# A change to a kernel

A Trainium2 kernel in raw Bass. Each change is traced through the code before it is run; then its result is given, and at the end why.

## The inputs

From the reference program:

~~~python
D_MODEL = 2048
BATCH = 1
SEQ = 512
DEPTH = 1
SB_HEADS = 8
SB_HEAD_DIM = 128
SB_WIDTH = SB_HEADS * SB_HEAD_DIM
SB_BLOCK = 128
HG_HEADS = 8
HG_KEY_DIM = 128
HG_VAL_DIM = 128
HG_K_WIDTH = HG_HEADS * HG_KEY_DIM
HG_V_WIDTH = HG_HEADS * HG_VAL_DIM
HG_CHUNK = 64
IN_COLS = 3 * SB_WIDTH + 2 * HG_K_WIDTH + 2 * HG_V_WIDTH + 2 * D_MODEL
D_FF = 5632
CONV_WIDTH = 3
EPS = 1e-6
kernel_name = "hybrid_stickbreaking_hgrn2_convffn"
_drawn_inputs = setup_inputs
def setup_inputs(seed: int = 0) -> dict:
    key = jax.random.key(seed)
    ks = jax.random.split(key, 16)
    f32 = jnp.float32
    nrm = lambda k, shape, s: jax.random.normal(k, shape, f32) * s
    return {
        "x": nrm(ks[0], (BATCH, SEQ, D_MODEL), 1.0),
        "g_mix": 1.0 + nrm(ks[1], (DEPTH, D_MODEL), 0.02),
        "w_in": nrm(ks[2], (DEPTH, D_MODEL, IN_COLS), D_MODEL ** -0.5),
        "g_q": 1.0 + nrm(ks[3], (DEPTH, SB_HEAD_DIM), 0.02),
        "g_k": 1.0 + nrm(ks[4], (DEPTH, SB_HEAD_DIM), 0.02),
        "lb_logits": nrm(ks[5], (DEPTH + 1, HG_K_WIDTH), 0.5),
        "g_hg_out": 1.0 + nrm(ks[6], (DEPTH, HG_VAL_DIM), 0.02),
        "p_a": nrm(ks[7], (DEPTH, SB_WIDTH, D_MODEL), SB_WIDTH ** -0.5),
        "p_b": nrm(ks[8], (DEPTH, HG_V_WIDTH, D_MODEL), HG_V_WIDTH ** -0.5),
        "w_o": nrm(ks[9], (DEPTH, D_MODEL, D_MODEL), D_MODEL ** -0.5),
        "g_ffn": 1.0 + nrm(ks[10], (DEPTH, D_MODEL), 0.02),
        "w_up": nrm(ks[11], (DEPTH, D_MODEL, 2 * D_FF), D_MODEL ** -0.5),
        "conv_w": nrm(ks[12], (DEPTH, CONV_WIDTH, 2 * D_FF), CONV_WIDTH ** -0.5),
        "conv_b": nrm(ks[13], (DEPTH, 2 * D_FF), 0.02),
        "w_down": nrm(ks[14], (DEPTH, D_FF, D_MODEL), D_FF ** -0.5),
    }
def setup_inputs(seed=0):
    import zlib
    import numpy as np
    out = dict(_drawn_inputs(seed))
    spreads = {}
    factors = {'g_mix': 4.102,
     'g_q': 28.393,
     'g_k': 26.674,
     'lb_logits': 2.908,
     'g_hg_out': 8.0,
     'g_ffn': 13.263,
     'conv_b': 13.085}
    for name, (base, spread) in spreads.items():
        noise = np.random.default_rng([zlib.crc32(name.encode()), seed]).standard_normal(out[name].shape)
        drawn = base * np.exp(spread * noise) if base else spread * noise
        out[name] = __import__('jax').numpy.asarray(drawn.astype(out[name].dtype))
    for name, factor in factors.items():
        out[name] = (out[name] * factor).astype(out[name].dtype)
    return out
~~~

## The kernel

This version passes the check below. Parts that the changes do not touch are left out, as marked.

~~~python
import numpy as np
import concourse.bass as bass
from concourse import mybir
F32 = mybir.dt.float32
F32R = mybir.dt.float32r
I32 = mybir.dt.int32
ALU = mybir.AluOpType
ACT = mybir.ActivationFunctionType
P = 128
SEQ = 512
DM = 2048
KT = DM // P
HEADS = 8
FF = 5632
FT = FF // P
# ... lines 16 to 23 left out
LEVELS = 7
HEAD_UNITS = 22
HEAD_TILES = 11
HEADS_PER_BODY = 2
BODY1 = HEADS_PER_BODY * HEAD_UNITS
UNITS1 = HEADS * HEAD_UNITS
# ... lines 30 to 50 stand in the diff
            (A22, T4, 2, 0), (S1, T1, 2, 1), (S3, T3, 3, 0)]
DVE_STEPS4 = 7
TILES2 = HEADS * HEAD_TILES
TILES3 = TILES2 + 2 * KT
ROW = [0, 512, 896, 1152, 1280]
P_MIX, P_FFN, P_CONV = 0, KT, 2 * KT
# ... lines 57 to 60 left out
NPAR = P_GQ + 3
EXP_LN_SET, SIGMOID_SET = 6, 2
DVE_STEPS1, ACT_STEPS1 = 110, 18
class Steps:
    def __init__(self, eng, sem):
        self.eng, self.sem, self.base, self.n = eng, sem, 0, 0
# ... lines 67 to 69 left out
    def wait(self, back=0):
        self.eng.wait_ge(self.sem, self.base + (self.n - back))
def build_program(nc, x_t, wstream, wslots, params, out_t):
    gates_dram = nc.dram_tensor("gates_scratch", (KT, 2, P, SEQ), F32, kind="Internal").ap()
    base = (nc.sbuf_base + 63) // 64 * 64
    T = SEQ * 4
    def sb(name, cols, at, dt=F32):
        return nc.alloc_sbuf_tensor_at(name, [P, cols], dt, offset=base + at)
# ... lines 78 to 81 left out
    R2 = R1 + 2 * KT * T
# ... lines 83 to 94 left out
    NZ = ROW[4]
# ... lines 96 to 100 left out
    at = R3 + 12 * NZ
    S = sb("S", NB * SEQ, at)
# ... lines 103 to 117 left out
    c0 = R4 + 12 * T
# ... lines 119 to 125 left out
    c1 = c0 + 24 * P + 4 * LEVELS * 64
# ... lines 127 to 129 left out
    w4_lo = [sb(f"w4_lo{j}", WC, a, F32R) for j, a in enumerate(ring_at)]
    w4_hi = [sb(f"w4_hi{j}", WC, a + 4 * WC, F32R) for j, a in enumerate(ring_at)]
# ... lines 132 to 138 left out
    t_raw = sb("t_raw", 4 * HALF, c0)
    assert c0 + 2 * T <= c1
    s_at = [R1 + 28 * K, R1 + 60 * K, R4 - 4 * T, R4 - 2 * T] + [R4 + 2 * T * j for j in range(4)]
    s_hi = [sb(f"s_hi{j}", SEQ, a, F32R) for j, a in enumerate(s_at)]
    s_raw = [sb(f"s_raw{j}", SEQ, a + T) for j, a in enumerate(s_at)]
    s_lo = [sb(f"s_lo{j}", SEQ, a + T, F32R) for j, a in enumerate(s_at)]
# ... lines 145 to 152 stand in the diff
    ones = sb("ones", P, c0)
    c0 += 4 * P
    par = sb("par", NPAR, c0)
    c0 = (c0 + 4 * NPAR + 31) // 32 * 32
    lb = sb("lb", 4 * HEADS, c0)
    c0 += 16 * HEADS
    gq_s = sb("gq_s", 1, c0)
    wait_cell = sb("wait_cell", 1, c0 + 32)
# ... lines 161 to 163 left out
    bank = [nc.alloc_psum_tensor(f"bank{j}", [P, SEQ], F32) for j in range(8)]
    Z = bank[2:6]
    misc_a, misc_b = bank[6], bank[7]
    BANKS2, BANKS3 = [2, 3, 4, 5], [6, 7]
    sem = nc.alloc_semaphore
# ... lines 169 to 177 left out
    sumsq_ready, rms_sum, rms_ms, rms_rs, rms_step = (
        sem(n) for n in ("sumsq_ready", "rms_sum", "rms_ms", "rms_rs", "rms_step"))
# ... lines 180 to 189 left out
    yb_ready = sem("yb_ready")
    gate_stored = [sem(f"gate_stored{j}") for j in range(2)]
    y_hi_ready, y_ready = sem("y_hi_ready"), sem("y_ready")
    gate_in = [sem(f"gate_in{j}") for j in range(2)]
    gate_sig, m_raw_ready, m_hi_ready, m_ready = (
        sem("gate_sig"), sem("m_raw_ready"), sem("m_hi_ready"), sem("m_ready"))
    xr_in = [sem(f"xr_in{j}") for j in range(2)]
    h_stored = [sem(f"h_stored{j}") for j in range(2)]
    h_sq_ready, v_raw_ready, t_step, t_ready, v_hi_ready, v_ready = (
        sem("h_sq_ready"), sem("v_raw_ready"), sem("t_step"), sem("t_ready"), sem("v_hi_ready"), sem("v_ready"))
    w4_in = [sem(f"w4_in{j}") for j in range(RING)]
    w4_step, w4_sums, w4_hi_ready, w4_ready, slot_done = (
        sem("w4_step"), sem("w4_sums"), sem("w4_hi_ready"), sem("w4_ready"), sem("slot_done"))
    p1_ready, up_out, first_out, a_ready, dve4_step = (
        sem("p1_ready"), sem("up_out"), sem("first_out"), sem("a_ready"), sem("dve4_step"))
    pad_ready, conv_start, conv_ready, silu_ready = (
# ... lines 206 to 226 stand in the diff
            return bass.AP(tensor=a.tensor, offset=a.offset, ap=[list(a.ap[0]), [SEQ + P, NB], [1, P]])
        return bass.AP(tensor=a.tensor, offset=a.offset + m,
                       ap=[list(a.ap[0]), [SEQ + P, NB], [2 * m, 64 // m], [1, m]])
    def halves(t, m, c=SEQ):
        return t[:, 0:c].rearrange("p (g two r) -> p g two r", two=2, r=m)
    LEVEL_AT = {0: (0, 0), 1: (0, 256), 2: (1, 0), 3: (1, 256), 4: (0, 0), 5: (0, 256), 6: (1, 0)}
    ROUND = [(0, 1, 2, 3), (4, 5, 6)]
    with nc.Block() as block:
        @block.sync
        def _(sp_):
            def load_unit(n, slot):
                sp_.dma_start(w_raw[slot][:, :], wstream[n, :, :]
                              if isinstance(n, int) else wstream[bass.ds(n, 1), :, :]
                              .rearrange("o p c -> (o p) c")).then_inc(w_in_slot[slot], 16)
# ... lines 241 to 261 left out
        def _(pool):
# ... lines 263 to 294 left out
            with pool.Fori(0, HEADS) as h:
                for k in range(4):
                    j, which = k % 2, k // 2
# ... lines 298 to 316 left out
            with pool.Fori(0, KT // 2 - 1) as r:
                for j in range(2):
                    pool.wait_ge(tile_out, r * 2 + (2 + TILES3 + j + 1))
                    pool.dma_start(cols(out_t, r * 2 + j), hb[j][:, :]).then_inc(h_stored[j], 16)
                    pool.dma_start(xr[j][:, :], cols(x_t, r * 2 + (j + 2))).then_inc(xr_in[j], 16)
            for j in range(2):
                c = KT - 2 + j
                pool.wait_ge(tile_out, 2 + TILES3 + c + 1)
# ... lines 325 to 341 stand in the diff
            def split_hi(n, slot, arrived):
                act.wait_ge(w_in_slot[slot], arrived)
                act.wait_ge(unit_done, n + 1)
                act.activation(w_hi[slot][:, :], w_raw[slot][:, :], ACT.Copy).then_inc(w_hi_ready, 1)
# ... lines 346 to 473 left out
            with act.Fori(0, KT // 2) as i:
                for c in range(2):
                    for p in range(2):
# ... lines 477 to 480 left out
                        if p == 1:
                            act.wait_ge(m_raw_ready, i * 2 + (c + 1))
                            act.activation(cols(m_hi, i * 2 + c), cols(m_raw, i * 2 + c),
                                           ACT.Copy).then_inc(m_hi_ready, 1)
            def tile3(c):
                i = c // 2
                act.wait_ge(tile_out, 2 + TILES3 + c + 1)
                if c % 2 == 0 and i >= 3:
                    act.wait_ge(v_ready, i - 2)
                at_ = SEQ * (1 - c % 2)
                act.activation(v_raw[i % 3][:, at_:at_ + SEQ], hb[c % 2][:, :], ACT.Copy,
                               scale=col(par, P_FFN + c)).then_inc(v_raw_ready, 1)
                act.activation(sq[:, :], hb[c % 2][:, :], ACT.Square).then_inc(h_sq_ready, 1)
            def hi_kp(i):
# ... lines 495 to 508 stand in the diff
                    split_ahead(START3, i, 4, p)
                    if p == 0 and 0 < i < 6:
                        hi_kp(i - 1)
                    if p % 2 == 1:
                        tile3(2 * i + p // 2)
            split_ahead(START3, KP - 1, 4, 0)
# ... lines 515 to 620 stand in the diff
            def split_lo(n, slot):
                dve.wait_ge(w_hi_ready, n + 1)
                dve.tensor_tensor(w_lo[slot][:, :], w_raw[slot][:, :], w_hi[slot][:, :].bitcast(F32),
# ... lines 624 to 632 left out
            dve.sem_inc(tile_out, 2)
# ... lines 634 to 894 left out
            def tile3(c):
                j, i = c % 2, c // 2
                done = START3 + 2 * c + 2 if i < KP - 1 else START4 - 1 + j
# ... lines 898 to 907 left out
            def t_sums(i):
                v = v_raw[i % 3]
                dve.wait_ge(v_raw_ready, 2 * i + 2)
                if i > 0:
                    dve.wait_ge(v_ready, i)
# ... lines 913 to 918 left out
            def lo_kp(i):
                dve.wait_ge(v_hi_ready, i + 1)
                dve.tensor_tensor(part(v_lo[i], 0, 3), part(v_raw[i % 3], 0, 3), part(v_hi[i], 0, 3).bitcast(F32),
                                  ALU.subtract)
                dve.tensor_tensor(part(v_lo[i], 3, 4), t_raw[:, :], part(v_hi[i], 3, 4).bitcast(F32),
# ... lines 924 to 934 stand in the diff
                                  blocks(w, 0).unsqueeze(1).broadcast_to((P, 2, P)),
                                  blocks(w, A22, 2).rearrange("p (a c) -> p a c", a=2),
                                  ALU.add).then_inc(w4_step, 1)
                dve.wait_ge(w4_step, u * 2 + 1)
# ... lines 939 to 949 stand in the diff
                for p in range(4):
                    split_ahead(START3, i, 4, p)
# ... lines 952 to 954 left out
                        lo_kp(i - 1)
                    if p == 3 and i < 6:
# ... lines 957 to 1011 stand in the diff
                    ins.then_inc(dve4_step, 1)
                elif which == 0:
# ... lines 1014 to 1110 stand in the diff
            def three(out, slot, kk, hi, lo, first, last):
                wh = w_hi[slot][:, kk * P:(kk + 1) * P]
                wl = w_lo[slot][:, kk * P:(kk + 1) * P]
                nc.tensor.matmul(out, wh, hi, start=first, stop=False)
                nc.tensor.matmul(out, wh, lo, start=False, stop=False)
                return nc.tensor.matmul(out, wl, hi, start=False, stop=last)
            def unit(n, slot, b, hi, lo, k0, first, last, ready=None, step=None, halfway=None):
                pe.wait_ge(w_ready, n + 1)
                for kk in range(UK):
                    if ready is not None and kk % step == 0:
                        pe.wait_ge(ready, (k0 + kk) // step + 1)
                    ins = three(bank[b][:, :], slot, kk, cols(hi, k0 + kk), cols(lo, k0 + kk),
# ... lines 1123 to 1125 left out
                ins.then_inc(unit_done, 1)
# ... lines 1127 to 1131 left out
            def to_tokens():
                for b in range(NB):
                    ins = nc.tensor.transpose(misc_b[:, b * P:(b + 1) * P], v_in[:, b * P:(b + 1) * P], ident[:, :])
                ins.then_inc(vt_done, 1)
            def mix(out):
                for b in range(NB):
                    ins = nc.tensor.matmul(out[:, b * P:SEQ], v_tok[:, b * P:(b + 1) * P],
# ... lines 1139 to 1228 left out
            def unit3(i, p, c, half):
                if half == 0:
                    pe.wait_ge(tile_out, i * 2 + (TILES3 + c + 1))
                pe.wait_ge(m_ready, UK * (half + 1))
                unit(i * 4 + (START3 + p), p, BANKS3[c], m_hi, m_lo, UK * half, half == 0, half == 1)
            with pe.Fori(0, KP - 1) as i:
                for p in range(4):
# ... lines 1236 to 1294 stand in the diff
def weight_stream(w_in, p_a, p_b, w_o):
    s = np.empty((START4, P, UC), np.float32)
# ... lines 1297 to 1299 left out
        order = [h, H + h, 2 * H + h, 4 * H + h, 3 * H + h, 5 * H + h, 6 * H + h,
                 7 * H + 2 * h, 7 * H + 2 * h + 1, 7 * H + KT + 2 * h, 7 * H + KT + 2 * h + 1]
# ... lines 1302 to 1305 left out
    s[START3:START4] = column_tiles(w_o).reshape(UNITS3, P, UC)
    s[START4 - 3], s[START4 - 2] = s[START4 - 2].copy(), s[START4 - 3].copy()
    return s
def slot_stream(w_up, w_down):
    s = np.empty((SLOTS, P, SC), np.float32)
# ... lines 1311 to 1323 stand in the diff
def kernel(x, g_mix, w_in, g_q, g_k, lb_logits, g_hg_out, p_a, p_b, w_o, g_ffn, w_up, conv_w, conv_b, w_down):
    import concourse.bacc as bacc
    from concourse.bass_utils import run_bass_kernel_spmd
    f = lambda a: np.asarray(a)
    x, g_mix, w_in, g_q, g_k, lb_logits, g_hg_out, p_a, p_b, w_o, g_ffn, w_up, conv_w, conv_b, w_down = map(
# ... lines 1329 to 1341 left out
    out = nc.dram_tensor("out_t", (P, KT * SEQ), F32, kind="ExternalOutput").ap()
# ... lines 1343 to 1345 left out
~~~

## The check

Each version is built for the chip and then run in the instruction-level simulator with its race detector on. The run must end, and the outputs must be finite and agree with the reference within bounds. A version can fail by a data race, a semaphore race, a deadlock, NaN or inf, wrong values, a read of memory that it has not written, or a refusal by the build. The simulator fills memory that was never written with NaN and refuses most reads of bytes that still belong to an earlier tile.

## Change 1, to the kernel above

~~~diff
--- before.py
+++ after.py
@@ -30,21 +30,42 @@
 UNITS2 = 2 * KT
 UNITS3 = 2 * KT
 GROUP = 4
-GROUPS = FT // GROUP
 START2 = UNITS1
 START3 = START2 + UNITS2
 START4 = START3 + UNITS3
 HALF = SEQ // 2
 KP = KT // 2
+CYCLE = KP + GROUP
 RING = 6
 SC = 4 * P
 WC = 7 * P
-CYCLE = KP + GROUP
-FIRST = GROUP * KP
-BODY = 2 * GROUP * CYCLE
-BODIES = (GROUPS - 1) // 2
-TAIL = FIRST + BODIES * BODY
-SLOTS = TAIL + KT
+GROUPS_F = [[0, 1]] + [list(range(4 * g + 2, 4 * g + 6)) for g in range(10)] + [[FT - 2, FT - 1]]
+STAGES, END_STAGES, END = 2, 8, 168
+def feed_forward_slots():
+    def down(g, cs):
+        nonlocal d
+        d += len(cs)
+        return ("down", [(c, d - len(cs) + j) for j, c in enumerate(cs)], GROUPS_F[g])
+    slots, d = [], 0
+    for f in range(FT):
+        slots += [("up", f, kp) for kp in range(KP)]
+        if 2 <= f < 6:
+            slots += [down(0, range(4 * (f - 2) + 2 * j, 4 * (f - 2) + 2 * j + 2)) for j in range(2)]
+        elif f >= 6:
+            slots += [down((f - 2) // 4, [4 * ((f - 2) % 4) + j]) for j in range(4)]
+    slots += [down(10, [c]) for c in range(8, 12)]
+    slots += [down(11, [c, c + 1]) for c in list(range(12, KT, 2)) + list(range(0, 12, 2))]
+    return slots + [down(10, [c]) for c in range(12, KT)]
+TABLE = feed_forward_slots()
+SLOTS = len(TABLE)
+LOOP0, BODY, LOOPS = 56, 96, 4
+LOOP_END = LOOP0 + LOOPS * BODY
+UPS = [sum(t[0] == "up" for t in TABLE[:n]) for n in range(SLOTS + 1)]
+START_F = [TABLE.index(("up", f, 0)) for f in range(FT)]
+assert SLOTS == 528 and TABLE[LOOP0] == ("up", 6, 0) and TABLE[LOOP_END] == ("up", 38, 0)
+DOWNS = sorted((d, c) for t in TABLE if t[0] == "down" for c, d in t[1])
+assert END == min(d for t in TABLE[START_F[-1] + CYCLE:] for c, d in t[1])
+assert [d for d, c in DOWNS] == list(range(len(GROUPS_F) * KT))
 S4, A12, A22, A11, S1, S3, S2 = range(7)
 B21, B22, B11, T1, T3, T2, T4 = range(7)
 PRODUCTS = [(A11, B11, 0, 0), (S2, T2, 0, 1), (A12, B21, 1, 0), (S4, B22, 1, 1),
@@ -145,8 +166,9 @@
     PAD = 2
     a_pad = [sb("a_gate", SEQ + PAD, tile[8]), sb("a_val", SEQ + PAD, tile[8] + T + 32)]
     y_gate, y_val = sb("y_gate", SEQ, tile[10] + 64), sb("y_val", SEQ, tile[11] + 64)
-    stage = [sb(f"stage{j}", SEQ, c0 + 64 + T * j) for j in range(2)]
-    assert c0 + 64 + 2 * T <= c1
+    stage = [sb(f"stage{j}", SEQ, c0 + 64 + T * j) for j in range(STAGES)]
+    assert c0 + 64 + STAGES * T <= c1
+    stage_end = [sb(f"stage_end{j}", SEQ, R2 + T * j) for j in range(END_STAGES)]
     u_sum, v_sum, g_sum = sb("u_sum", HALF, 28 * K), sb("v_sum", HALF, 29 * K), sb("g_sum", SEQ, 30 * K)
     r_tok4 = sb("r_tok4", SEQ, 46 * K)
     c0 = c1
@@ -206,21 +228,38 @@
         sem("pad_ready"), sem("conv_start"), sem("conv_ready"), sem("silu_ready"))
     s_raw_ready, s_hi_ready, s_ready = sem("s_raw_ready"), sem("s_hi_ready"), sem("s_ready")
     down_out = sem("down_out")
-    added = [sem(f"added{j}") for j in range(2)]
+    added = [sem(f"added{j}") for j in range(STAGES + END_STAGES)]
     stage_free = sem("stage_free")
     act_step, dve_step = sem("act_step"), sem("dve_step")
     def cols(t, j, n=SEQ):
         return t[:, bass.ds(j * n, n)] if not isinstance(j, int) else t[:, j * n:(j + 1) * n]
     def col(t, j):
         return t[:, bass.ds(j, 1)] if not isinstance(j, int) else t[:, j:j + 1]
-    def slot(i, c):
-        at_ = FIRST + c
-        up = (c < 0 or c % CYCLE < KP) and (not isinstance(i, int) or FIRST + i * BODY + c < TAIL)
-        return i * BODY + at_, at_ % RING, i * (BODY // RING) + (at_ // RING + 1), up
-    def up_before(i, c):
-        return i * (2 * GROUP * KP) + (FIRST + (c if c < 0 else c // CYCLE * KP + c % CYCLE))
-    def exists(i, c):
-        return not isinstance(i, int) or FIRST + i * BODY + c < SLOTS
+    def place(n):
+        if isinstance(n, int):
+            return n, n % RING, n // RING + 1
+        i, c = n
+        at_ = LOOP0 + c
+        return i * BODY + at_, at_ % RING, i * (BODY // RING) + (at_ // RING + 1)
+    def entry(n):
+        return TABLE[n] if isinstance(n, int) else TABLE[LOOP0 + n[1]]
+    def later(n, k):
+        return n + k if isinstance(n, int) else (n[0], n[1] + k)
+    def is_up(n):
+        return entry(n)[0] == "up"
+    def exists(n):
+        return not isinstance(n, int) or n < SLOTS
+    def ups_before(n):
+        return UPS[n] if isinstance(n, int) else n[0] * (UPS[LOOP0 + BODY] - UPS[LOOP0]) + UPS[LOOP0 + n[1]]
+    def group_of(n, f):
+        return f if isinstance(n, int) else n[0] * 8 + f
+    def stage_of(d):
+        if d < END:
+            return stage[d % STAGES], added[d % STAGES], 16 * (d // STAGES + 1)
+        j = (d - END) % END_STAGES
+        return stage_end[j], added[STAGES + j], 16 * ((d - END) // END_STAGES + 1)
+    def down_of(n, d):
+        return d if isinstance(n, int) else n[0] * 32 + d
     def diagonal(m):
         a = S[:, 0:1]
         if m == 0:
@@ -325,17 +364,20 @@
                 pool.dma_start(cols(out_t, c), hb[j][:, :]).then_inc(h_stored[j], 16)
             for j in range(2):
                 pool.wait_ge(h_stored[j], 16 * KT // 2)
-            pool.sem_inc(stage_free, 2)
-            for d in range(GROUPS * KT):
-                c = d % KT
+            pool.sem_inc(stage_free, STAGES)
+            seen = 0
+            for d, c in DOWNS:
+                buf, done, _ = stage_of(d)
                 pool.wait_ge(down_out, GROUP + d + 1)
-                pool.dma_start(out_t[:, c * SEQ:(c + 1) * SEQ], stage[d % 2][:, :],
-                               accum_op=ALU.add).then_inc(added[d % 2], 16)
-                if d > 0:
-                    pool.wait_ge(added[(d - 1) % 2], 16 * ((d - 1) // 2 + 1))
+                pool.dma_start(out_t[:, c * SEQ:(c + 1) * SEQ], buf[:, :], accum_op=ALU.add).then_inc(done, 16)
+                while seen < (d if d < END else d - END_STAGES + 2):
+                    _, done, value = stage_of(seen)
+                    pool.wait_ge(done, value)
                     pool.sem_inc(stage_free, 1)
-            for j in range(2):
-                pool.wait_ge(added[j], 16 * GROUPS * KT // 2)
+                    seen += 1
+            for d in range(seen, len(DOWNS)):
+                _, done, value = stage_of(d)
+                pool.wait_ge(done, value)
         @block.scalar
         def _(act):
             steps = Steps(act, act_step)
@@ -495,14 +537,14 @@
                 act.wait_ge(t_ready, i + 1)
                 act.activation(v_hi[i][:, 0:3 * HALF], v_raw[i % 3][:, 0:3 * HALF], ACT.Copy)
                 act.activation(v_hi[i][:, 3 * HALF:VC], t_raw[:, :], ACT.Copy).then_inc(v_hi_ready, 1)
-            def hi_slot(i, c):
-                if exists(i, c):
-                    n, ring, loads, up = slot(i, c)
-                    if up:
-                        act.wait_ge(w4_sums, up_before(i, c) + 1)
+            def hi_slot(n):
+                if exists(n):
+                    at_, ring, loads = place(n)
+                    if is_up(n):
+                        act.wait_ge(w4_sums, ups_before(n) + 1)
                     else:
                         act.wait_ge(w4_in[ring], loads * 16)
-                    width = WC if up else SC
+                    width = WC if is_up(n) else SC
                     act.activation(w4_hi[ring][:, 0:width], w4_raw[ring][:, 0:width], ACT.Copy).then_inc(w4_hi_ready, 1)
             for i in range(KP - 1):
                 for p in range(4):
@@ -515,106 +557,116 @@
             split_ahead(START3, KP - 1, 4, 1)
             act.wait_ge(unit_done, WSLOTS + START4 - 2)
             hi_kp(5)
-            hi_slot(0, -FIRST)
+            hi_slot(0)
             hi_kp(6)
-            hi_slot(0, 1 - FIRST)
+            hi_slot(1)
             tile3(KT - 2)
-            hi_slot(0, 2 - FIRST)
-            def p1_copy(i, fl):
-                act.wait_ge(slot_done, i * BODY + (FIRST + (fl * KP if fl < 0 else fl * CYCLE) + KP))
-                f = fl + GROUP
-                if fl >= 0:
-                    act.wait_ge(first_out, 2)
-                    act.wait_ge(up_out, i * (2 * GROUP) + (f - 2))
+            hi_slot(2)
+            def p1_copy(n, f):
+                act.wait_ge(slot_done, place(n)[0] - n_since(n, f))
+                if f > 1:
+                    act.wait_ge(first_out, 1)
+                    act.wait_ge(up_out, group_of(n, f - 1))
                 elif f > 0:
-                    act.wait_ge((first_out, up_out)[f % 2], (f + 1) // 2)
-                b0 = 4 * (f % 2) if fl < 0 else 0
+                    act.wait_ge(up_out, 1)
+                b0 = 4 * (f == 1)
                 act.activation(g_sum[:, 0:HALF], bank[b0][:, 0:HALF], ACT.Copy).then_inc(p1_ready, 1)
-            def conv_term(i, fl, which):
-                f = i * (2 * GROUP) + (fl + GROUP)
-                act.wait_ge(a_ready, f * 2 + (which + 1))
-                if not isinstance(f, int) or f > 0:
-                    act.wait_ge(s_raw_ready, f)
-                at_ = f * 4 + (P_CONV + 4 * FT * which)
+            def n_since(n, f):
+                return (n if isinstance(n, int) else LOOP0 + n[1]) - (START_F[f] + KP)
+            def conv_term(n, f, which):
+                fn = group_of(n, f)
+                act.wait_ge(a_ready, fn * 2 + (which + 1))
+                if f > 0:
+                    act.wait_ge(s_raw_ready, fn)
+                at_ = fn * 4 + (P_CONV + 4 * FT * which)
                 act.activation((y_gate, y_val)[which][:, :], a_pad[which][:, PAD:PAD + SEQ], ACT.Identity,
                                scale=col(par, at_ + 2), bias=col(par, at_ + 3)).then_inc(conv_start, 1)
-            def silu(i, fl):
-                act.wait_ge(conv_ready, i * (2 * GROUP) + (fl + GROUP + 1))
+            def silu(n, f):
+                act.wait_ge(conv_ready, group_of(n, f + 1))
                 act.activation(y_gate[:, :], y_gate[:, :], ACT.Silu).then_inc(silu_ready, 1)
-            def s_high(i, fl):
-                act.wait_ge(s_raw_ready, i * (2 * GROUP) + (fl + GROUP + 1))
-                k = (fl + GROUP) % 8
-                act.activation(s_hi[k][:, :], s_raw[k][:, :], ACT.Copy).then_inc(s_hi_ready, 1)
-            def take_down(i, c):
-                fl, ci = c // CYCLE, c % CYCLE - KP
-                if isinstance(i, int) and FIRST + i * BODY + c >= TAIL:
-                    d = FIRST + i * BODY + c - TAIL + (GROUPS - 1) * KT
+            def s_high(n, f):
+                act.wait_ge(s_raw_ready, group_of(n, f + 1))
+                act.activation(s_hi[f % 8][:, :], s_raw[f % 8][:, :], ACT.Copy).then_inc(s_hi_ready, 1)
+            def take_down(n):
+                act.wait_ge(slot_done, place(n)[0] + 1)
+                for c, d in entry(n)[1]:
+                    if d < END:
+                        act.wait_ge(stage_free, down_of(n, d + 1))
+                    elif d >= END + END_STAGES:
+                        act.wait_ge(stage_free, STAGES + d - END_STAGES + 1)
+                    act.activation(stage_of(d)[0][:, :], bank[GROUP + d % GROUP][:, :], ACT.Copy).then_inc(down_out, 1)
+            act.sem_inc(down_out, GROUP)
+            def position(n):
+                hi_slot(later(n, 3))
+                at_ = n if isinstance(n, int) else LOOP0 + n[1]
+                kind = TABLE[at_]
+                if kind[0] == "down":
+                    f = max(g for g in range(FT) if START_F[g] <= at_)
+                    q = at_ - START_F[f]
                 else:
-                    d = i * (8 * GROUP) + (GROUP * fl + ci)
-                j, b = (c % 2, 4 + c % 4)
-                act.wait_ge(slot_done, i * BODY + (FIRST + c + 1))
-                act.wait_ge(stage_free, d + 1)
-                act.activation(stage[j][:, :], bank[b][:, :], ACT.Copy).then_inc(down_out, 1)
-            act.sem_inc(down_out, GROUP)
-            for c in range(-FIRST, 0):
-                hi_slot(0, c + 3)
-                if c == -FIRST:
+                    f, q = kind[1], kind[2]
+                if at_ == 0:
                     tile3(KT - 1)
-                if c == 2 - FIRST:
+                if at_ == 2:
                     act.wait_ge(unit_done, WSLOTS + START4)
                     hi_kp(7)
-                if c == 6 - FIRST:
+                if at_ == 6:
                     inv_sqrt_start(rms_ms, 2, rms_rs)
-                fl, q = c // KP, c % KP
-                if fl > -GROUP:
+                if f in (1, 2) and q < KP:
                     if q == 0:
-                        p1_copy(0, fl - 1)
+                        p1_copy(n, f - 1)
                     if q == 2:
-                        if fl == 1 - GROUP:
+                        if f == 1:
                             for j in range(2):
                                 act.wait_ge(h_stored[j], 16 * KT // 2)
-                        conv_term(0, fl - 1, 0)
+                        conv_term(n, f - 1, 0)
                     if q == 3:
-                        conv_term(0, fl - 1, 1)
+                        conv_term(n, f - 1, 1)
                     if q == 4:
-                        silu(0, fl - 1)
+                        silu(n, f - 1)
                     if q == 7:
-                        s_high(0, fl - 1)
-            p1_copy(0, -1)
-            conv_term(0, -1, 0)
-            conv_term(0, -1, 1)
-            def body4(i):
+                        s_high(n, f - 1)
+                if f > 2:
+                    if q == 1:
+                        silu(n, f - 1)
+                    if q == 6:
+                        s_high(n, f - 1)
+                if 2 <= f < 6:
+                    if q == KP:
+                        p1_copy(n, f)
+                    if q == KP + 1:
+                        take_down(later(n, -1))
+                        conv_term(n, f, 0)
+                        conv_term(n, f, 1)
+                        take_down(n)
+                if 6 <= f < FT - 1:
+                    if q > KP:
+                        take_down(later(n, -1))
+                    if q == KP:
+                        p1_copy(n, f)
+                    if q == KP + 2:
+                        conv_term(n, f, 0)
+                    if q == KP + 3:
+                        conv_term(n, f, 1)
+                        take_down(n)
+                if f == FT - 1:
+                    if q == KP:
+                        p1_copy(n, f)
+                        conv_term(n, f, 0)
+                        conv_term(n, f, 1)
+                        silu(n, f)
+                    if q > KP:
+                        take_down(later(n, -1))
+                    if q == KP + 2:
+                        s_high(n, f)
+            for n in range(LOOP0):
+                position(n)
+            with act.Fori(0, LOOPS) as i:
                 for c in range(BODY):
-                    fl, q = divmod(c, CYCLE)
-                    hi_slot(i, c + 3)
-                    if q > KP:
-                        take_down(i, c - 1)
-                    if q == 1:
-                        silu(i, fl - 1)
-                    if q == 6:
-                        s_high(i, fl - 1)
-                    if q == KP:
-                        p1_copy(i, fl)
-                    if isinstance(i, int) and fl == 2 * GROUP - 1:
-                        if q == KP:
-                            conv_term(i, fl, 0)
-                            conv_term(i, fl, 1)
-                            silu(i, fl)
-                        if q == KP + 2:
-                            s_high(i, fl)
-                    else:
-                        if q == KP + 2:
-                            conv_term(i, fl, 0)
-                        if q == KP + 3:
-                            conv_term(i, fl, 1)
-                            take_down(i, c)
-            with act.Fori(0, BODIES - 1) as i:
-                body4(i)
-            body4(BODIES - 1)
-            for c in range(BODY, BODY + KT):
-                hi_slot(BODIES - 1, c + 3)
-                take_down(BODIES - 1, c - 1)
-            take_down(BODIES - 1, BODY + KT - 1)
+                    position((i, c))
+            for n in range(LOOP_END, SLOTS):
+                position(n)
+            take_down(SLOTS - 1)
         @block.vector
         def _(dve):
             steps = Steps(dve, dve_step)
@@ -924,11 +976,11 @@
                                   ALU.subtract).then_inc(v_ready, 1)
             def blocks(t, j, n=1):
                 return t[:, j * P:(j + n) * P]
-            def sums(i, c):
-                if not exists(i, c) or not slot(i, c)[3]:
+            def sums(n):
+                if not exists(n) or not is_up(n):
                     return
-                n, ring, loads, up = slot(i, c)
-                u = up_before(i, c)
+                at_, ring, loads = place(n)
+                u = ups_before(n)
                 w = w4_raw[ring]
                 dve.wait_ge(w4_in[ring], loads * 16)
                 dve.tensor_tensor(blocks(w, S1, 2).rearrange("p (a c) -> p a c", a=2),
@@ -939,11 +991,11 @@
                 dve.tensor_tensor(blocks(w, S2), blocks(w, S1), blocks(w, A11), ALU.add).then_inc(w4_step, 1)
                 dve.wait_ge(w4_step, u * 2 + 2)
                 dve.tensor_tensor(blocks(w, S4), blocks(w, A12), blocks(w, S2), ALU.add).then_inc(w4_sums, 1)
-            def lo_slot(i, c):
-                if exists(i, c):
-                    n, ring, loads, up = slot(i, c)
-                    width = WC if up else SC
-                    dve.wait_ge(w4_hi_ready, n + 1)
+            def lo_slot(n):
+                if exists(n):
+                    at_, ring, loads = place(n)
+                    width = WC if is_up(n) else SC
+                    dve.wait_ge(w4_hi_ready, at_ + 1)
                     dve.tensor_tensor(w4_lo[ring][:, 0:width], w4_raw[ring][:, 0:width],
                                       w4_hi[ring][:, 0:width].bitcast(F32), ALU.subtract).then_inc(w4_ready, 1)
             for i in range(KP - 1):
@@ -957,55 +1009,55 @@
                         t_sums(i)
             split_ahead(START3, KP - 1, 4, 0)
             split_ahead(START3, KP - 1, 4, 1)
-            sums(0, -FIRST)
+            sums(0)
             lo_kp(5)
             t_sums(6)
-            sums(0, 1 - FIRST)
-            lo_slot(0, -FIRST)
+            sums(1)
+            lo_slot(0)
             lo_kp(6)
             tile3(KT - 2)
-            sums(0, 2 - FIRST)
-            lo_slot(0, 1 - FIRST)
-            def combine(i, fl):
-                f = i * (2 * GROUP) + (fl + GROUP)
-                b0 = 4 * (fl % 2) if fl < 0 else 0
-                dve.wait_ge(p1_ready, f + 1)
+            sums(2)
+            lo_slot(1)
+            def combine(n, f):
+                fn = group_of(n, f)
+                b0 = 4 * (f == 1)
+                dve.wait_ge(p1_ready, fn + 1)
                 dve.tensor_tensor(u_sum[:, :], bank[b0][:, HALF:SEQ], g_sum[:, 0:HALF],
                                   ALU.subtract).then_inc(dve4_step, 1)
-                dve.wait_ge(dve4_step, f * DVE_STEPS4 + 1)
+                dve.wait_ge(dve4_step, fn * DVE_STEPS4 + 1)
                 dve.tensor_tensor(v_sum[:, :], u_sum[:, :], bank[b0 + 3][:, 0:HALF],
                                   ALU.subtract).then_inc(dve4_step, 1)
                 dve.scalar_tensor_tensor(out=g_sum[:, HALF:SEQ], in0=bank[b0 + 2][:, HALF:SEQ], scalar=-1.0,
                                          in1=u_sum[:, :], op0=ALU.mult, op1=ALU.subtract).then_inc(dve4_step, 1)
-            def take_up(i, fl):
-                f = i * (2 * GROUP) + (fl + GROUP)
-                b0 = 4 * (fl % 2) if fl < 0 else 0
-                dve.wait_ge(dve4_step, f * DVE_STEPS4 + 2)
+            def take_up(n, f):
+                fn = group_of(n, f)
+                b0 = 4 * (f == 1)
+                dve.wait_ge(dve4_step, fn * DVE_STEPS4 + 2)
                 dve.tensor_tensor(a_pad[1][:, PAD:PAD + SEQ].rearrange("p (a c) -> p a c", a=2),
                                   v_sum[:, :].unsqueeze(1).broadcast_to((P, 2, HALF)),
                                   bank[b0 + 2][:, :].rearrange("p (a c) -> p a c", a=2), ALU.add).then_inc(dve4_step, 1)
-                dve.wait_ge(dve4_step, f * DVE_STEPS4 + 3)
+                dve.wait_ge(dve4_step, fn * DVE_STEPS4 + 3)
                 dve.tensor_tensor(a_pad[0][:, PAD:PAD + SEQ], bank[b0 + 1][:, :], g_sum[:, :],
-                                  ALU.add).then_inc((up_out, first_out)[int(fl < 0 and fl % 2 == 1)], 1)
-            def normalise(i, fl):
-                f = i * (2 * GROUP) + (fl + GROUP)
-                if fl >= 0:
-                    dve.wait_ge(up_out, i * (2 * GROUP) + (fl + 3))
+                                  ALU.add).then_inc(first_out if f == 1 else up_out, 1)
+            def normalise(n, f):
+                fn = group_of(n, f)
+                if f == 1:
+                    dve.wait_ge(first_out, 1)
                 else:
-                    dve.wait_ge((up_out, first_out)[fl % 2], (fl + GROUP) // 2 + 1)
+                    dve.wait_ge(up_out, group_of(n, max(f, 1)))
                 dve.tensor_tensor(a_pad[0][:, PAD:PAD + SEQ], a_pad[0][:, PAD:PAD + SEQ], r_tok4[:, :],
                                   ALU.mult).then_inc(a_ready, 1)
-                dve.wait_ge(dve4_step, f * DVE_STEPS4 + 4)
+                dve.wait_ge(dve4_step, fn * DVE_STEPS4 + 4)
                 dve.tensor_tensor(a_pad[1][:, PAD:PAD + SEQ], a_pad[1][:, PAD:PAD + SEQ], r_tok4[:, :],
                                   ALU.mult).then_inc(a_ready, 1)
-            def conv_tap(i, fl, which, tap):
-                f = i * (2 * GROUP) + (fl + GROUP)
-                y, at_ = (y_gate, y_val)[which], f * 4 + (P_CONV + 4 * FT * which)
+            def conv_tap(n, f, which, tap):
+                fn = group_of(n, f)
+                y, at_ = (y_gate, y_val)[which], fn * 4 + (P_CONV + 4 * FT * which)
                 if tap == 1:
-                    dve.wait_ge(conv_start, f * 2 + (which + 1))
-                    dve.wait_ge(a_ready, f * 2 + (which + 1))
+                    dve.wait_ge(conv_start, fn * 2 + (which + 1))
+                    dve.wait_ge(a_ready, fn * 2 + (which + 1))
                 else:
-                    dve.wait_ge(dve4_step, f * DVE_STEPS4 + (5 + which))
+                    dve.wait_ge(dve4_step, fn * DVE_STEPS4 + (5 + which))
                 ins = dve.scalar_tensor_tensor(out=y[:, :], in0=a_pad[which][:, PAD - 2 + tap:PAD - 2 + tap + SEQ],
                                                scalar=col(par, at_ + tap), in1=y[:, :], op0=ALU.mult, op1=ALU.add)
                 if tap == 1:
@@ -1014,97 +1066,101 @@
                     ins.then_inc(conv_ready, 1)
                 else:
                     ins.then_inc(dve4_step, 1)
-            def product(i, fl):
-                f = i * (2 * GROUP) + (fl + GROUP)
-                dve.wait_ge(silu_ready, f + 1)
-                dve.wait_ge(dve4_step, f * DVE_STEPS4 + 7)
-                dve.tensor_tensor(s_raw[(fl + GROUP) % 8][:, :], y_gate[:, :], y_val[:, :],
+            def product(n, f):
+                fn = group_of(n, f)
+                dve.wait_ge(silu_ready, fn + 1)
+                dve.wait_ge(dve4_step, fn * DVE_STEPS4 + 7)
+                dve.tensor_tensor(s_raw[f % 8][:, :], y_gate[:, :], y_val[:, :],
                                   ALU.mult).then_inc(s_raw_ready, 1)
-            def s_low(i, fl):
-                k = (fl + GROUP) % 8
-                dve.wait_ge(s_hi_ready, i * (2 * GROUP) + (fl + GROUP + 1))
+            def s_low(n, f):
+                k = f % 8
+                dve.wait_ge(s_hi_ready, group_of(n, f + 1))
                 dve.tensor_tensor(s_lo[k][:, :], s_raw[k][:, :], s_hi[k][:, :].bitcast(F32),
                                   ALU.subtract).then_inc(s_ready, 1)
-            for c in range(-FIRST, 0):
-                sums(0, c + 3)
-                lo_slot(0, c + 2)
-                fl, q = c // KP, c % KP
-                if c == -FIRST:
+            def position(n):
+                sums(later(n, 3))
+                lo_slot(later(n, 2))
+                at_ = n if isinstance(n, int) else LOOP0 + n[1]
+                f = max(g for g in range(FT) if START_F[g] <= at_)
+                q = at_ - START_F[f]
+                if at_ == 0:
                     tile3(KT - 1)
                     steps.wait()
                     dve.tensor_copy(tmp[:, :], og[:, :]).then_inc(sumsq_ready, 1)
-                if c == 1 - FIRST:
+                if at_ == 1:
                     t_sums(7)
                     dve.wait_ge(sumsq_ready, 2)
                     dve.memset(a_pad[0][:, 0:PAD], 0.0)
                     dve.memset(a_pad[1][:, 0:PAD], 0.0).then_inc(pad_ready, 1)
-                if c == 3 - FIRST:
+                if at_ == 3:
                     lo_kp(7)
-                if c == 6 - FIRST:
+                if at_ == 6:
                     token_mean(2, bank[7])
-                if c == 7 - FIRST:
+                if at_ == 7:
                     token_factor(2, r_tok4[:, :])
                     dve.wait_ge(pad_ready, 1)
                     for j in range(2):
                         dve.wait_ge(h_stored[j], 16 * KT // 2)
-                if fl > -GROUP:
+                if f in (1, 2):
                     if q == 0:
-                        combine(0, fl - 1)
+                        combine(n, f - 1)
                     if q == 1:
-                        take_up(0, fl - 1)
+                        take_up(n, f - 1)
                     if q == 2:
-                        normalise(0, fl - 1)
+                        normalise(n, f - 1)
                     if q == 3:
-                        conv_tap(0, fl - 1, 0, 1)
+                        conv_tap(n, f - 1, 0, 1)
                     if q == 4:
-                        conv_tap(0, fl - 1, 0, 0)
+                        conv_tap(n, f - 1, 0, 0)
                     if q == 5:
-                        conv_tap(0, fl - 1, 1, 1)
-                        conv_tap(0, fl - 1, 1, 0)
+                        conv_tap(n, f - 1, 1, 1)
+                        conv_tap(n, f - 1, 1, 0)
                     if q == 6:
-                        product(0, fl - 1)
+                        product(n, f - 1)
                     if q == 7:
-                        s_low(0, fl - 1)
-            combine(0, -1)
-            take_up(0, -1)
-            normalise(0, -1)
-            def body4(i):
+                        s_low(n, f - 1)
+                if f > 2:
+                    if q < 2:
+                        conv_tap(n, f - 1, 0, 1 - q)
+                    if 2 <= q < 4:
+                        conv_tap(n, f - 1, 1, 3 - q)
+                    if q == 5:
+                        product(n, f - 1)
+                    if q == 7:
+                        s_low(n, f - 1)
+                if 2 <= f < 6:
+                    if q == KP:
+                        combine(n, f)
+                        take_up(n, f)
+                    if q == KP + 1:
+                        normalise(n, f)
+                if 6 <= f < FT - 1:
+                    if q == KP:
+                        combine(n, f)
+                    if q == KP + 1:
+                        take_up(n, f)
+                    if q == KP + 2:
+                        normalise(n, f)
+                if f == FT - 1:
+                    if q == KP:
+                        combine(n, f)
+                        take_up(n, f)
+                        normalise(n, f)
+                        conv_tap(n, f, 0, 1)
+                        conv_tap(n, f, 0, 0)
+                    if q == KP + 1:
+                        conv_tap(n, f, 1, 1)
+                        conv_tap(n, f, 1, 0)
+                        product(n, f)
+                    if q == KP + 3:
+                        s_low(n, f)
+            for n in range(LOOP0):
+                position(n)
+            with dve.Fori(0, LOOPS) as i:
                 for c in range(BODY):
-                    fl, q = divmod(c, CYCLE)
-                    sums(i, c + 3)
-                    lo_slot(i, c + 2)
-                    if q < 2:
-                        conv_tap(i, fl - 1, 0, 1 - q)
-                    if 2 <= q < 4:
-                        conv_tap(i, fl - 1, 1, 3 - q)
-                    if q == 5:
-                        product(i, fl - 1)
-                    if q == 7:
-                        s_low(i, fl - 1)
-                    if q == KP:
-                        combine(i, fl)
-                    if isinstance(i, int) and fl == 2 * GROUP - 1:
-                        if q == KP:
-                            take_up(i, fl)
-                            normalise(i, fl)
-                            conv_tap(i, fl, 0, 1)
-                            conv_tap(i, fl, 0, 0)
-                        if q == KP + 1:
-                            conv_tap(i, fl, 1, 1)
-                            conv_tap(i, fl, 1, 0)
-                            product(i, fl)
-                        if q == KP + 3:
-                            s_low(i, fl)
-                    else:
-                        if q == KP + 1:
-                            take_up(i, fl)
-                        if q == KP + 2:
-                            normalise(i, fl)
-            with dve.Fori(0, BODIES - 1) as i:
-                body4(i)
-            body4(BODIES - 1)
-            for c in range(BODY, BODY + KT):
-                lo_slot(BODIES - 1, c + 2)
+                    position((i, c))
+            for n in range(LOOP_END, SLOTS):
+                position(n)
         @block.tensor
         def _(pe):
             pe.sem_inc(unit_done, WSLOTS)
@@ -1236,59 +1292,57 @@
                     unit3(i, p, p // 2, p % 2)
             for p in range(4):
                 unit3(KP - 1, p, p % 2, p // 2)
-            def up_slot(i, c, kp, b0):
-                n, ring, loads, up = slot(i, c)
-                pe.wait_ge(w4_ready, n + 1)
+            def up_slot(n):
+                _, f, kp = entry(n)
+                at_, ring, loads = place(n)
+                if f == 0:
+                    pe.wait_ge(v_ready, kp + 1)
+                if f == 1 and kp == 0:
+                    pe.wait_ge(rms_ms, 2)
+                if f > 1 and kp == 0:
+                    pe.wait_ge(up_out, group_of(n, f - 1))
+                pe.wait_ge(w4_ready, at_ + 1)
                 for w, x, b, half in PRODUCTS:
-                    out = bank[b0 + b][:, half * HALF:(half + 1) * HALF]
+                    out = bank[4 * (f == 1) + b][:, half * HALF:(half + 1) * HALF]
                     wh, wl = (t[ring][:, w * P:(w + 1) * P] for t in (w4_hi, w4_lo))
                     xh, xl_ = (t[kp][:, x * HALF:(x + 1) * HALF] for t in (v_hi, v_lo))
                     nc.tensor.matmul(out, wh, xh, start=kp == 0 and half == 0, stop=False, skip_group_check=True)
                     nc.tensor.matmul(out, wh, xl_, start=False, stop=False, skip_group_check=True)
                     ins = nc.tensor.matmul(out, wl, xh, start=False, stop=kp == KP - 1, skip_group_check=True)
                 ins.then_inc(slot_done, 1)
-            def down_slot(i, c, b, parity, d):
-                n, ring, loads, up = slot(i, c)
-                pe.wait_ge(down_out, d + 1)
-                pe.wait_ge(w4_ready, n + 1)
-                for kk in range(GROUP):
-                    wh, wl = (t[ring][:, kk * P:(kk + 1) * P] for t in (w4_hi, w4_lo))
-                    sh, sl = s_hi[parity * GROUP + kk][:, :], s_lo[parity * GROUP + kk][:, :]
-                    nc.tensor.matmul(bank[b][:, :], wh, sh, start=kk == 0, stop=False)
-                    nc.tensor.matmul(bank[b][:, :], wh, sl, start=False, stop=False)
-                    ins = nc.tensor.matmul(bank[b][:, :], wl, sh, start=False, stop=kk == GROUP - 1)
+            def down_slot(n):
+                _, tiles, fs = entry(n)
+                at_, ring, loads = place(n)
+                pe.wait_ge(first_out, 1)
+                pe.wait_ge(s_ready, group_of(n, fs[-1] + 1))
+                pe.wait_ge(w4_ready, at_ + 1)
+                for j, (c, d) in enumerate(tiles):
+                    pe.wait_ge(down_out, down_of(n, d + 1))
+                    out = bank[GROUP + d % GROUP][:, :]
+                    for k, f in enumerate(fs):
+                        kk = j * len(fs) + k
+                        wh, wl = (t[ring][:, kk * P:(kk + 1) * P] for t in (w4_hi, w4_lo))
+                        sh, sl = s_hi[f % 8][:, :], s_lo[f % 8][:, :]
+                        nc.tensor.matmul(out, wh, sh, start=k == 0, stop=False)
+                        nc.tensor.matmul(out, wh, sl, start=False, stop=False)
+                        ins = nc.tensor.matmul(out, wl, sh, start=False, stop=f == fs[-1])
                 ins.then_inc(slot_done, 1)
-            for c in range(-FIRST, 0):
-                f, kp = divmod(c + FIRST, KP)
-                if f == 0:
-                    pe.wait_ge(v_ready, kp + 1)
-                if c == KP - FIRST:
-                    pe.wait_ge(rms_ms, 2)
-                if f >= 2 and kp == 0:
-                    pe.wait_ge((up_out, first_out)[f % 2], 1)
-                up_slot(0, c, kp, 4 * (f % 2))
-                if c == 3 - FIRST:
+            def slot4(n):
+                if is_up(n):
+                    up_slot(n)
+                else:
+                    down_slot(n)
+                if isinstance(n, int) and n == 3:
                     pe.wait_ge(tile_out, 2 + TILES3 + KT)
                     pe.wait_ge(sumsq_ready, 2)
                     sum_squares(bank[7], tmp[:, :]).then_inc(rms_sum, 1)
-            def body4(i):
+            for n in range(LOOP0):
+                slot4(n)
+            with pe.Fori(0, LOOPS) as i:
                 for c in range(BODY):
-                    fl, q = divmod(c, CYCLE)
-                    if q == 0:
-                        pe.wait_ge(up_out, i * (2 * GROUP) + (fl + GROUP - 2))
-                    if q < KP:
-                        up_slot(i, c, q, 0)
-                    else:
-                        if q == KP:
-                            pe.wait_ge(first_out, 2)
-                            pe.wait_ge(s_ready, i * (2 * GROUP) + (GROUP + fl // GROUP * GROUP))
-                        down_slot(i, c, GROUP + q - KP, fl // GROUP, i * (8 * GROUP) + (GROUP * fl + q - KP))
-            with pe.Fori(0, BODIES - 1) as i:
-                body4(i)
-            body4(BODIES - 1)
-            pe.wait_ge(s_ready, FT)
-            for c in range(KT):
-                down_slot(BODIES - 1, BODY + c, GROUP + c % 4, (GROUPS - 1) % 2, (GROUPS - 1) * KT + c)
+                    slot4((i, c))
+            for n in range(LOOP_END, SLOTS):
+                slot4(n)
 def column_tiles(w):
     k, n = w.shape
     return w.reshape(k // UC, UK, P, n // P, P).transpose(3, 0, 2, 1, 4).reshape(n // P, k // UC, P, UC)
@@ -1311,13 +1365,12 @@
     up = w_up.reshape(KP, 2, P, 2, FT, P).transpose(4, 0, 2, 3, 1, 5)
     a11, a12, a21, a22 = up[..., 0, 0, :], up[..., 0, 1, :], up[..., 1, 0, :], up[..., 1, 1, :]
     up = np.concatenate([a21, a12, a22, a11], axis=-1)
-    down = w_down.reshape(GROUPS, GROUP, P, KT, P).transpose(0, 3, 2, 1, 4).reshape(GROUPS * KT, P, SC)
-    for f in range(FT):
-        at = f * KP if f < GROUP else FIRST + (f - GROUP) * CYCLE
-        s[at:at + KP] = up[f]
-        if f >= GROUP:
-            s[at + KP:at + CYCLE] = down[(f - GROUP) * GROUP:(f - GROUP + 1) * GROUP]
-    s[TAIL:] = down[(GROUPS - 1) * KT:]
+    down = w_down.reshape(FT, P, KT, P).transpose(1, 0, 2, 3)
+    for n, slot in enumerate(TABLE):
+        if slot[0] == "up":
+            s[n] = up[slot[1], slot[2]]
+        else:
+            s[n] = np.concatenate([down[:, f, c] for c, d in slot[1] for f in slot[2]], axis=1)
     return s
 def channels(a):
     return a.reshape(-1, P).T
~~~

### Trace

**Step 1, the hunks in order.**
- Constants: `GROUPS`, `FIRST`, `BODIES`, `TAIL` go; `TABLE`, `GROUPS_F`, `UPS`, `START_F`, `DOWNS`, `LOOP0`, `END` come.
- Buffers: `stage` keeps two at `c0 + 64`; new `stage_end`, eight tiles at `R2`.
- Semaphores: `added` grows from 2 to 10. Helpers `place`, `entry`, `later`, `ups_before`, `group_of`, `stage_of`, `down_of` replace `slot` and `up_before`.
- Pool: 192 accumulating DMAs, freeing through `seen`.
- Scalar: `hi_slot`, `p1_copy`, `conv_term`, `silu`, `s_high`, `take_down`, `position`.
- Vector: `sums`, `lo_slot`, `combine`, `take_up`, `normalise`, taps, `product`, `s_low`, `position`.
- Tensor: `up_slot`, `down_slot`, `slot4`; only f=1 uses banks 4-7 for up sums.
- `slot_stream` packs from `TABLE`.

**Step 2, the table.** f=0,1 give 16 slots; f=2..5 give 8+2 each, so f=6 starts at 56 = `LOOP0`. f=6..37 take 32·12=384, so f=38 starts at 440 = `LOOP_END`. f=38..43 end at 512; then 4+8+4=16 downs give 528. The old count was 32+5·96+16=528 too, so hidden code that uses `SLOTS` and `RING` sees the same numbers. Downs: 16 for f=2..5, 152 for f=6..43, so `END`=168; then 4+16+4 reach 192=12·16. The asserts hold. Each group meets every c once: group 10 takes c 0..7 at f=42,43, then 8..11, then 12..15 last.

**Step 3, loop periodicity.** A body is 96 slots, f=6..13, 64 ups, 32 downs. 96 is divisible by 6, 32 by 4 and 2, and 8 f's match `f % 8`, so ring, bank, stage and s indices stay static. Does `later(n, 3)` at c=95 misread the kind? It reads `TABLE[154]`, an up of f=14; in the last trip the true slot is 442, an up of f=38. `ups_before` is i·64 + `UPS[154]`, linear as needed.

**Step 4, `up_out` and `first_out`.** `take_up` raises `first_out` only for f=1. After f=0 `up_out` is 1, after f=2 it is 2, after f it is f. `normalise` waits `max(f, 1)`; `p1_copy` of f=2 waits `first_out` 1 and of f≥3 `up_out` f-1, so `g_sum` is free. PE's f=2 waits `up_out` 1 (f=0 drained banks 0-3), f=3 waits 2, and so on. In loop trip i the wait is i·8+f-1. All counts agree.

**Step 5, f=1 in banks 4-7 against downs.** `down_slot` waits `first_out` 1, raised by the last DVE read of those banks, itself behind `dve4_step`. f=1 waits `rms_ms` 2, after bank 7's sum of squares. The first down is slot 24, `d`=0, bank 4. PSUM warns that two engines may not meet in one bank; PE's next use of bank 4 is d=4, waiting `down_out` 5, which is 4 initial plus one copy. A pair slot waits per tile: d=174 and 175 need copies 170 and 171, both in earlier slots. No cycle.

**Step 6, s operands.** Slot 24 waits `s_ready` 2. DVE's `s_low(1)` is at f=2, q=7, slot 23, ahead of any work that needs slot 24. Group 1 = [2..5] at f=6 waits 6; `s_low(5)` is at f=6, q=7. Is a buffer overwritten early? `product(10)` rewrites slot 2 at f=11, q=5, after `combine(10)` waited `p1_ready`, which follows `slot_done` through f=10's ups; group 1's last read is at f=9. At the end group 10 uses 6,7,0,1 and group 11 uses 2,3; group 9 (2..5) ended at f=41, and `product(42)` comes at f=43. Group 11 waits 44; `s_low(43)` is at position 511, and slot 516 is its first reader.

**Step 7, DVE and ACT ordering per f.** `dve4_step`: `combine` 3, `take_up` 1, taps the 5th, 6th and 7th. f=2 enters `combine` at slot 24, after taps of f=1 at q 3..5 and `product(1)` at q=6; sequence order stays f by f. `conv_term(2)` waits `s_raw_ready` 2, so y buffers are drained. `silu(f-1)` at q=1 waits DVE's q=1 tap. At f=43, slot 508, ACT waits for `conv_ready`; DVE at 508 needs `a_ready`, its own, and `conv_start` from ACT's earlier lines. `hi_slot(511)` precedes these. `p1_copy` resolves to i·96+`START_F[f]`+8, with f=1 at slot 16 giving 16. No deadlock.

**Step 8, stages and DRAM accumulation.** `stage_free` starts at 2; d waits d+1, so d-2 has landed. Pool after issuing d waits for d-1. In the tail, issuing d follows landing of 0..d-8; d=176 waits 2+169, and Pool after d=175 has `seen`=169. d=168..175 need no free wait. The DMA page warns that accumulates to the same bytes lose updates unless the earlier semaphore is awaited: repeats of one c are 16 apart (c=8 at 168 and 184, c=12 at 172 and 188), more than 8 in flight. `added[j]` never has two DMAs in flight: d+2, in the tail d+8, is issued after d is awaited. The final loop drains `seen`..191.

**Step 9, first stage use is earlier.** Slot 24 instead of 40. `stage` overlays `t_raw`, whose readers are `hi_kp(7)` at position 2 and `lo_kp(7)` at 3; PE's slot 7 waits `v_ready` 8, and `take_down` waits `slot_done` 25. `stage_free` also follows all `h_stored`.

**Step 10, `stage_end` at R2.** First write is d=168, after `slot_done` 513, beyond every up slot (508), so anything there that only up products read is dead. If the weight ring, parameters or live s buffers lay in the 16 KiB from `R2`, it would clash. `R1` spans 64 KiB, and s_at[0] and s_at[1] lie inside it; R3, `ring_at` and the v placements are left out, so this cannot be closed from print.

**Step 11, data.** `down[:, f, c]` is [P, P]; a pair slot concatenates tile 0's f's, then tile 1's, matching `kk = j * len(fs) + k`; width 512=`SC`. `up[f, kp]` is unchanged.

**Step 12, weighing.** Counts, banks, s reuse and accumulation order all close. The riskiest new access is the `stage_end` write at `R2`; `act.wait_ge(slot_done, place(n)[0] + 1)` puts it after all up products, but the bytes' owner is unprinted. The forecast is a pass, with that overlay as the chief doubt.

Verdict before the run: it passes the check (chance of passing: 79 in 100).

### Result

The version passed the check. It also gave the right result on a Trainium2 chip.

## Why change 1 passed

A near version failed with a data race:

~~~text
RaceCondition: Single-core race (core 0)
READ(out_t) without proper synchronization with prior op WRITE(out_t) that updates added2 to 48, but this READ only waited on added2 >= 32. Both are SDMA packets (numbered per (queue, engine) ring, over the whole run, in the order their producers registered them): prior is packets on SWDGE queue 0 (qPoolDynamic) engines 0,1,2,3,4,5,6,7,8,9,10,11,12,13,14,15 (#265 on engine 0); current is packets on SWDGE queue 0 (qPoolDynamic) engines 0,1,2,3,4,5,6,7,8,9,10,11,12,13,14,15 (#269 on engine 0): same ring (engine 0), but no packet from #265 up to (not including) #269 carries DMB, and a bit on the  [cut]
[cut]
~~~

From that version to this one:

~~~diff
--- before.py
+++ after.py
@@ -44,7 +44,8 @@
 def feed_forward_slots():
     def down(g, cs):
-        return ("down", [(c, d0[g] + c) for c in cs], GROUPS_F[g])
-    slots, d0 = [], list(range(0, 11 * KT, KT)) + [0]
-    d0[11] = d0[10] + 12
+        nonlocal d
+        d += len(cs)
+        return ("down", [(c, d - len(cs) + j) for j, c in enumerate(cs)], GROUPS_F[g])
+    slots, d = [], 0
     for f in range(FT):
         slots += [("up", f, kp) for kp in range(KP)]
@@ -54,6 +55,5 @@
             slots += [down((f - 2) // 4, [4 * ((f - 2) % 4) + j]) for j in range(4)]
     slots += [down(10, [c]) for c in range(8, 12)]
-    slots += [down(11, [c, c + 1]) for c in range(0, KT, 2)]
-    d0[10] += KT
+    slots += [down(11, [c, c + 1]) for c in list(range(12, KT, 2)) + list(range(0, 12, 2))]
     return slots + [down(10, [c]) for c in range(12, KT)]
 TABLE = feed_forward_slots()
~~~

The easiest place to break is the end of the output accumulation, where Pool keeps up to eight `accum_op=ALU.add` DMAs in flight. `while seen < (d if d < END else d - END_STAGES + 2)` means that, when d is issued, only 0..d-8 are known to have landed. Two adds to one column tile c must therefore be at least 8 apart in d.

Here d is numbered in table order, and group 11 runs 12..15 and then 0..11. So c=12 has d=172 and 188, c=8 has 168 and 184, and every repeat is 16 apart.

The near version numbered by `d0[g] + c`: group 11 had c=12 at 172+12=184, and group 10 had c=12 at 176+12=188, only 4 apart. `added2` is `added[STAGES + 0]`, raised by d=168, 176 and 184 to 16, 32 and 48. Before d=188 Pool had awaited 0..180, so `added2` only to 32. The message says exactly this, and #265 to #269 is also 4.

The deciding rule is from the Trainium skill's DMA page: an accumulate reads its destination and writes it later, so a DMA on the same bytes must wait for the earlier one's semaphore; the same ring does not order them.

The trace in hindsight. The forecast was right. Step 8 decided it: landing of 0..d-8 set against repeats 16 apart, with c=8 at 168 and 184 and c=12 at 172 and 188. That is the distance the near version lacked. Step 10 rested on left-out lines: who owns the 16 KiB from `R2` when `stage_end` is first written. The pass settles that doubt for the simulated run, and the chip run also gave the right result; the layout itself stays unprinted.

To carry over. When a change deepens the window of accumulating DMAs in flight or reorders them, compute for each destination the smallest distance between two adds and compare it with how far back the issuing queue has awaited completion.
